# A change to a kernel

A Trainium2 kernel in raw Bass. Each change is traced through the code before it is run; then its result is given, and at the end why.

## The inputs

From the reference program:

~~~python
D_MODEL = 1024
BATCH = 1
SEQ = 512
DEPTH = 1
DEC_BATCH = 8
DEC_SEQ = 4
PAST_LEN = 4096
PAGE_SIZE = 128
RET_HEADS = 4
RET_DK = 128
RET_DV = 128
GLA_HEADS = 4
GLA_DK = 64
GLA_DV = 128
GLA_GATE_RANK = 16
GLA_GATE_TAU = 16.0
D_FF = 2816
CONV_WIDTH = 3
CHUNK = 64
ROPE_BASE = 10000.0
EPS = 1e-6
SPLIT_SIZES = (RET_HEADS * RET_DK, RET_HEADS * RET_DK, RET_HEADS * RET_DV, RET_HEADS * RET_DV,
               GLA_HEADS * GLA_DK, GLA_HEADS * GLA_DK, GLA_HEADS * GLA_DV, GLA_HEADS * GLA_DV,
               GLA_GATE_RANK, D_MODEL, D_MODEL)
D_IN = (2 * RET_HEADS * RET_DK + 2 * RET_HEADS * RET_DV + 2 * GLA_HEADS * GLA_DK
        + 2 * GLA_HEADS * GLA_DV + GLA_GATE_RANK + 2 * D_MODEL)
kernel_name = 'hybrid_retention_gla_convffn_step'
_drawn_inputs = setup_inputs
def setup_inputs(seed: int = 0) -> dict:
    key = jax.random.key(seed)
    ks = jax.random.split(key, 24)
    f32 = jnp.float32
    def nrm(k, shape, scale):
        return jax.random.normal(k, shape, f32) * scale
    def gain(k, shape):
        return 1.0 + 0.02 * jax.random.normal(k, shape, f32)
    return {
        'x_prompt': nrm(ks[0], (BATCH, SEQ, D_MODEL), 1.0),
        'x_sample': nrm(ks[1], (DEC_BATCH, DEC_SEQ, D_MODEL), 1.0),
        'state_ret': nrm(ks[2], (DEPTH, DEC_BATCH, RET_HEADS, RET_DK, RET_DV), 0.3),
        'state_gla': nrm(ks[3], (DEPTH, DEC_BATCH, GLA_HEADS, GLA_DK, GLA_DV), 0.3),
        'cache_conv': nrm(ks[4], (DEPTH, DEC_BATCH, CONV_WIDTH - 1, D_FF), 1.0),
        'ln1': gain(ks[5], (DEPTH, D_MODEL)),
        'w_in': nrm(ks[6], (DEPTH, D_MODEL, D_IN), D_MODEL ** -0.5),
        'w_gate_up': nrm(ks[7], (DEPTH, GLA_GATE_RANK, GLA_HEADS * GLA_DK), GLA_GATE_RANK ** -0.5),
        'b_gate_up': nrm(ks[8], (DEPTH, GLA_HEADS * GLA_DK), 0.1),
        'g_ret': gain(ks[9], (DEPTH, RET_HEADS * RET_DV)),
        'g_gla': gain(ks[10], (DEPTH, GLA_HEADS * GLA_DV)),
        'w_ret_out': nrm(ks[11], (DEPTH, RET_HEADS * RET_DV, D_MODEL), (RET_HEADS * RET_DV) ** -0.5),
        'w_gla_out': nrm(ks[12], (DEPTH, GLA_HEADS * GLA_DV, D_MODEL), (GLA_HEADS * GLA_DV) ** -0.5),
        'w_o': nrm(ks[13], (DEPTH, D_MODEL, D_MODEL), D_MODEL ** -0.5),
        'ln2': gain(ks[14], (DEPTH, D_MODEL)),
        'w_up': nrm(ks[15], (DEPTH, D_MODEL, 2 * D_FF), D_MODEL ** -0.5),
        'conv_w': nrm(ks[16], (DEPTH, CONV_WIDTH, D_FF), CONV_WIDTH ** -0.5),
        'conv_b': nrm(ks[17], (DEPTH, D_FF), 0.02),
        'w_down': nrm(ks[18], (DEPTH, D_FF, D_MODEL), D_FF ** -0.5),
        'ln_f': gain(ks[19], (D_MODEL,)),
    }
def setup_inputs(seed=0):
    import zlib
    import numpy as np
    out = dict(_drawn_inputs(seed))
    spreads = {}
    factors = {'g_ret': 8.0, 'g_gla': 8.0, 'ln2': 2.74, 'conv_b': 5.473, 'ln_f': 2.84}
    for name, (base, spread) in spreads.items():
        noise = np.random.default_rng([zlib.crc32(name.encode()), seed]).standard_normal(out[name].shape)
        drawn = base * np.exp(spread * noise) if base else spread * noise
        out[name] = __import__('jax').numpy.asarray(drawn.astype(out[name].dtype))
    for name, factor in factors.items():
        out[name] = (out[name] * factor).astype(out[name].dtype)
    return out
~~~

## The kernel

This version passes the check below. Parts that the changes do not touch are left out, as marked.

~~~python
from contextlib import ExitStack
import numpy as np
import concourse.bass as bass
from concourse import mybir
F32 = mybir.dt.float32
F32R = mybir.dt.float32r
U32 = mybir.dt.uint32
ALU = mybir.AluOpType
ACT = mybir.ActivationFunctionType
P = 128
D_MODEL, SEQ, DEC_BATCH, DEC_SEQ, PAST_LEN = 1024, 512, 8, 4, 4096
HEADS, RET_DK, DV, GLA_DK, RANK = 4, 128, 128, 64, 16
D_FF, CONV_WIDTH, CHUNK, EPS = 2816, 3, 64, 1e-6
NS = DEC_BATCH * DEC_SEQ
NT = SEQ + NS
HALF = NT // 2
NJ = SEQ // P
NC = SEQ // CHUNK
KD = D_MODEL // P
KF = D_FF // P
UC = 256
EXT = 2 + SEQ + DEC_BATCH * (DEC_SEQ + 2)
CONV = EXT - 2
RQ, RK, RV, RG, GQ, GK, GV, GG, GA, MR = 0, 512, 1024, 1536, 2048, 2304, 2560, 3072, 3584, 3600
MG = MR + D_MODEL
HEAD_UNITS = [("gq", GQ), ("gk", GK), ("ga", GA), ("gv", GV), ("gv", GV + UC), ("rq", RQ), ("rq", RQ + UC),
              ("rk", RK), ("rk", RK + UC), ("rv", RV), ("rv", RV + UC), ("gg", GG), ("gg", GG + UC),
              ("rg", RG), ("rg", RG + UC)]
U_GATE = len(HEAD_UNITS)
U_WO = U_GATE + 12
U_UP = U_WO + 4
U_DOWN = U_UP + KF
U_END = U_DOWN + 12
V_LN1, V_LN2, V_LNF, V_GRET, V_GGLA, V_CW, V_CB = 0, 8, 16, 24, 28, 32, 32 + 3 * KF
NV = V_CB + KF
C1_ID, C1_ONE, C1_EPS, C1_N = 0, 128, 256, 264
C2_DS, C2_QD, C2_TL, C2_TLS, C2_BM, C2_U, C2_U4, C2_N = 0, 128, 256, 272, 276, 284, 412, 444
def constants():
# ... lines 39 to 43 left out
    c2 = np.zeros((P, C2_N), np.float64)
# ... lines 45 to 53 left out
        c2[:, C2_QD + NS * h:C2_QD + NS * (h + 1)] = gamma[h] ** (s % DEC_SEQ + 1)
        for t in range(NJ):
            c2[:, C2_TL + HEADS * t + h] = gamma[h] ** (SEQ - 1 - P * t - j) * scale
        c2[:NS, C2_TLS + h] = gamma[h] ** (DEC_SEQ - 1 - s % DEC_SEQ) * scale
        gap = np.arange(SEQ)[None, :] - j[:, None]
        decay[:, h] = np.where(gap >= 0, gamma[h] ** np.maximum(gap, 0) * scale, 0.0)
    c2[:NS, C2_BM:C2_BM + DEC_BATCH] = s[:, None] // DEC_SEQ == np.arange(DEC_BATCH)[None, :]
    c2[:, C2_U:C2_U + P] = chunk / 16.0
    c2[:NS, C2_U4:C2_U4 + NS] = same / 16.0
    half = RET_DK // 2
    inv = (10000.0 ** (-(np.arange(half, dtype=f) / f(half)).astype(np.float64))).astype(f)
    pos = np.concatenate([np.arange(SEQ), PAST_LEN + s % DEC_SEQ]).astype(f)
    ang = (inv[:, None] * pos[None, :]).astype(f).astype(np.float64)
    rope = np.stack([np.concatenate([np.cos(ang), np.cos(ang)]), np.concatenate([-np.sin(ang), np.sin(ang)])], 1)
    return c1, c2.astype(f), decay.astype(f), rope.astype(f)
def gamma4(h):
    return float((1.0 - 2.0 ** (-5.0 - h)) ** DEC_SEQ)
class Steps:
    def __init__(self, eng, sem):
        self.eng, self.sem, self.n, self.off = eng, sem, 0, 0
    def did(self, ins):
        ins.then_inc(self.sem, 1)
        self.n += 1
    def wait(self):
        self.eng.wait_ge(self.sem, self.off + self.n)
def aux_uses():
    names = ["ln1", ("x", NJ)] + [("x", j) for j in range(NJ)]
    names += [s[0] if len(s) == 1 and s[0] in ("rstd1", "vec", "cache") else s for s in middle_order() if s[0] in PSUM_STEPS]
    names += ["rstd2"] + [("tail", i) for i in range(3)] + [("y", m) for m in range(KD)] + ["rstdf"]
    return {n: k for k, n in enumerate(names)}
PSUM_STEPS = ("rstd1", "vec", "cache", "v", "z", "zs", "b", "kt", "gs", "gu", "go", "gw", "gn", "rk", "rs0", "rs1", "ro", "rw", "rp", "rn")
def middle_order():
    after = {
        (1, 0): [("vec",)], (1, 1): [("cache",)], (2, 1): [("sc",)], (3, 0): [("z",), ("zs",), ("la",)], (3, 1): [("v", 0)],
        (4, 0): [("v", 1)], (4, 1): [("b", 0), ("v", 2), ("ex", 0)],
        (5, 0): [("v", 3)], (5, 1): [("kt", 0), ("gs", 0), ("rope", 0)],
        (6, 0): [("gu", 0), ("gs", 1), ("rope", 1)], (6, 1): [("go", 0), ("gw", 0), ("rope", 2)],
        (7, 0): [("go", 1), ("gw", 1), ("b", 1), ("rope", 3)], (7, 1): [("ex", 1), ("rope", 4)],
# ... lines 92 to 104 left out
    order = [("n1",), ("sq1",), ("split", 1)]
    for u in range(U_GATE):
        for j in ((1,) if HEAD_UNITS[u][0] == "ga" else (0, 1)):
            order.append(("mt", u, j))
            if (u, j) == (0, 1):
                order.append(("rstd1",))
            if j == 1:
                order.append(("split", u + 2))
            order += after.get((u, j), [])
    return order
def build(nc, A, O):
    USE = aux_uses()
    ORDER = middle_order()
    ctx = ExitStack()
    base = (nc.sbuf_base + 31) // 32 * 32
    T = NT * 4
    def at(name, shape, off, dt=F32):
        return nc.alloc_sbuf_tensor_at(name, shape, dt, offset=base + off)
    UB = KD * UC * 4
# ... lines 124 to 140 left out
    R = o + T
# ... lines 142 to 144 left out
    vg_o = R + 12 * T
    VB = (NJ + 1) * HEADS * DV * 4
    vg = at("vg", [P, NJ, HEADS * DV], vg_o)
    vgs = at("vgs", [NS, HEADS * DV], vg_o + NJ * 2048)
    vr_o = vg_o + VB
    vr = at("vr", [P, NJ, HEADS * DV], vr_o)
    vrs = at("vrs", [NS, HEADS * DV], vr_o + NJ * 2048)
    C = vr_o + VB
# ... lines 153 to 160 left out
    gst = at("gst", [P, 2, NC, DV], g)
    az = at("az", [P, NJ, 256], g)
    azs = at("azs", [NS, 256], g + 4096); g += 8192
    s0g = at("s0g", [P, DEC_BATCH, DV], g); g += 4096
    ktn = at("ktn", [P, NJ, P], g); g += 2048
    kts = at("kts", [NS, P], g); g += 512
    gvm = at("gvm", [NS, DEC_BATCH, DV], g); g += 4096
    bcum, ebp, ebm, etl = (at(n, [P, NT], g + i * T) for i, n in enumerate(("bcum", "ebp", "ebm", "etl")))
    g += 4 * T
    o = C + 16 * T
    assert g + SEQ * 4 <= o
    vst = [at(f"vst{i}", [P, NT], o + i * T) for i in range(2)]
    dec = [at(f"dec{i}", [P, SEQ], (g, o)[i]) for i in range(2)]
# ... lines 174 to 177 left out
    swp, rsn = at("swp", [P, NT], o + T + 1024), at("rsn", [P, NT], o + 2 * T + 1024)
    o += 8192
    sqt, acc = at("sqt", [P, NT], o), at("acc", [P, NT], o + T)
    vrow = at("vrow", [NV, P], o + 2 * T)
    lnrow = at("lnrow", [KD, P], C + 16 * T)
    ln1 = at("ln1", [P, KD], C + 16 * T + 512)
    gsc = [at(f"gsc{i}", [P, NJ, P], o + i * T) for i in range(2)]
    gss = [at(f"gss{i}", [NS, NS], o + i * T + 2048) for i in range(2)]
    rsc = at("rsc", [P, 1280], o)
    RS0 = [0, 512, 896, 1152]
    mx = [at(f"mx{i}", [P, NT], o + i * T) for i in range(2)]
    o += 5120
    cosT, sinT = at("cosT", [P, NT], o), at("sinT", [P, NT], o + T)
    gsq, grs = at("gsq", [P, NT], o), at("grs", [P, NT], o + T)
    hsq = [sqt, gsq]
    o += 2 * T
    c2 = at("c2", [P, C2_N], o)
    o = (o + C2_N * 4 + 31) // 32 * 32
    pt = at("pt", [P, KF, 18], o)
    END = o + KF * 18 * 4
    assert base + END <= nc.sbuf_usable_end, (base + END, nc.sbuf_usable_end)
    rkn = at("rkn", [P, NJ, P], vg_o)
    rks = at("rks", [NS, P], vg_o + 2048)
    rvm = at("rvm", [NS, DEC_BATCH, DV], vg_o + 2560)
    rqs = at("rqs", [P, NS], vg_o + 6656)
    rss = at("rss", [NS, NS], vg_o + 6784)
    rst = at("rst", [P, DV], vg_o + 6912)
    mhi = at("mhi", [P, KD, NT], R, F32R)
    mlo = at("mlo", [P, KD, NT], R + KD * T, F32R)
    gsig = at("gsig", [P, 4, NT], vr_o)
# ... lines 208 to 224 left out
    def vec(i):
        return vecs[:, i:i + 1]
    mm = ctx.enter_context(nc.psum_tensor("mm", [P, 4, 512], F32))
    ax = ctx.enter_context(nc.psum_tensor("ax", [P, 4, 512], F32))
    def slot(j):
        return mm[:, 2 * j:2 * j + 2, 0:HALF]
    def halves(t):
        return t.rearrange("p (a b) -> p a b", a=2)
    def bank(name, b):
        return ax[:, 2 * (USE[name] % 2) + b, :]
    def bank2(name):
        k = 2 * (USE[name] % 2)
        return ax[:, k:k + 2, 0:HALF]
    def sem(name):
        return ctx.enter_context(nc.semaphore(name))
# ... lines 240 to 250 left out
    act_step, dve_step, pool_step = sem("act_step"), sem("dve_step"), sem("pool_step")
# ... lines 252 to 255 left out
    rstd_ready = sem("rstd_ready")
    ones_row, masks_clear = sem("ones_row"), sem("masks_clear")
    z_abs, ln_done, la_ready = sem("z_abs"), sem("ln_done"), sem("la_ready")
    b_gap, decays, qkd_ready = sem("b_gap"), sem("decays"), sem("qkd_ready")
    s0g_in, s0g_out, gst_out = map(sem, ("s0g_in", "s0g_out", "gst_out"))
    gvm_ready, rvm_ready = sem("gvm_ready"), sem("rvm_ready")
    osq_done, o_ready = sem("osq_done"), sem("o_ready")
    swapped, qk_ready = sem("swapped"), sem("qk_ready")
    dec_in = [sem(f"dec_in{i}") for i in range(2)]
    s0r_in = [sem(f"s0r_in{i}") for i in range(2)]
    s0r_out = [sem(f"s0r_out{i}") for i in range(2)]
    rst_out = sem("rst_out")
    silu_done, y_prod, y_hi, y_lo = map(sem, ("silu_done", "y_prod", "y_hi", "y_lo"))
# ... lines 269 to 275 left out
    def fills(j, u):
        return u + 1 if j == 1 or u < 2 else u
    F0 = [fills(j, U_GATE - 1) for j in range(2)]
    FW = [n + 16 for n in F0]
    FU = [n + 4 for n in FW]
    FD = [n + KF for n in FU]
    def aux_wait_filled(eng, name):
        k = USE[name]
        eng.wait_ge(aux_filled[k % 2], k // 2 + 1)
    def aux_wait_drained(eng, name):
        k = USE[name]
        eng.wait_ge(aux_drained[k % 2], k // 2 + 1)
    def aux_take(eng, name):
        k = USE[name]
        if k >= 2:
            eng.wait_ge(aux_drained[k % 2], k // 2)
    def filled_sem(name):
        return aux_filled[USE[name] % 2]
    def drained_sem(name):
        return aux_drained[USE[name] % 2]
    def gla_out(h):
        return gqk[:, h // 2 + 2 * (1 - h % 2), :]
    NORMS = [s for s in ORDER if s[0] in ("gn", "rn")]
    def normed(s):
        return gla_out(s[1]) if s[0] == "gn" else qk[:, s[1], :]
    def y_parts(n):
        h = n % HEADS
        return ysil[n % 2 + (0 if n < HEADS else 2)], (HEADS + h if n < HEADS else h), \
            ("gn", h) if n < HEADS else ("rn", h)
    def vdst(h):
        big, small = (vg, vgs) if h < HEADS else (vr, vrs)
        c = (h % HEADS) * DV
        return big[:, :, c:c + DV], small[:, c:c + DV]
    @block.sync
    def _(sp):
        sp.dma_start(c1[:, :], A["c1"]).then_inc(c1_in, 16)
        sp.dma_start(x_smp[:, :], A["x_sample"].rearrange("b t d -> (b t) d")).then_inc(x_in[NJ], 16)
        xp = A["x_prompt"][0].rearrange("(j p) d -> p j d", p=P)
        for j in range(NJ):
            sp.dma_start(x_nat[:, j, :], xp[:, j, :]).then_inc(x_in[j], 16)
        w_in = A["w_in"][0].rearrange("(k p) n -> p k n", p=P)
        w_o = A["w_o"][0].rearrange("(k p) n -> p k n", p=P)
        w_up = A["w_up"][0].rearrange("(k p) n -> p k n", p=P)
        w_down = A["w_down"][0].rearrange("(k p) n -> p k n", p=P)
        w_ret = A["w_ret_out"][0].rearrange("(k p) n -> p k n", p=P)
        w_gla = A["w_gla_out"][0].rearrange("(k p) n -> p k n", p=P)
        def load(s, free, first, second, n1=4, n2=4):
            if free is not None:
                if not isinstance(free, int):
                    free = sp.snap(free)
                sp.wait_ge(lo_ready, free)
            sp.dma_start(raw[s][:, 0:n1, :], first).then_inc(landed[s], 16)
            sp.dma_start(raw[s][:, n1:n1 + n2, :], second).then_inc(landed[s], 16)
        def cols(w, c):
            return w[:, 0:4, bass.ds(c, UC)], w[:, 4:8, bass.ds(c, UC)]
        for u, (_, c) in enumerate(HEAD_UNITS):
            load(u % 2, u - 1 if u >= 2 else None, *cols(w_in, c))
        with sp.Fori(1, 3) as it:
            for n in range(6):
                u, q, kind = U_GATE + n, n // 3, n % 3
                free = it * 6 + (u - 7)
                if kind == 0:
                    load(u % 2, free, *cols(w_in, it * 512 + (MR + UC * q - 512)))
                elif kind == 1:
                    load(u % 2, free, *cols(w_in, it * 512 + (MG + UC * q - 512)))
                else:
                    c = bass.ds(it * 512 + (UC * q - 512), UC)
                    load(u % 2, free, w_ret[:, :, c], w_gla[:, :, c])
        with sp.Fori(1, 3) as it:
            for n in range(2):
                u = U_WO + n
                load(u % 2, it * 2 + (u - 3), *cols(w_o, it * 512 + (UC * n - 512)))
        with sp.Fori(1, KF // 2 + 1) as it:
            load(U_UP % 2, it * 2 + (U_UP - 3), *cols(w_up, it * UC - UC))
            load((U_UP + 1) % 2, it * 2 + (U_UP - 2), *cols(w_up, it * UC + (D_FF - UC)))
        with sp.Fori(1, 3) as it:
            for n in range(6):
                u, q, part = U_DOWN + n, n // 3, n % 3
                c = bass.ds(it * 512 + (UC * q - 512), UC)
                k0, n2 = 8 * part, 4 if part < 2 else 2
                load(u % 2, it * 6 + (u - 7), w_down[:, k0:k0 + 4, c], w_down[:, k0 + 4:k0 + 4 + n2, c], 4, n2)
        aux_wait_drained(sp, ("tail", 2))
        sp.dma_start(O[6][0, 0], tail_nat[0:2, :]).then_inc(conv_out, 16)
        sp.dma_start(O[7][0].rearrange("b r d -> (b r) d"), tail_nat[2:18, :]).then_inc(conv_out, 16)
        yp = O[0][0].rearrange("(j p) d -> p j d", p=P)
        for n, j in enumerate((0, 2)):
            sp.wait_ge(y_done, n + 1)
            sp.dma_start(yp[:, j, :], y_nat[:, j, :]).then_inc(y_out, 16)
        sp.wait_ge(y_done, 3)
        sp.dma_start(O[1].rearrange("b t d -> (b t) d"), y_smp[:, :]).then_inc(y_out, 16)
        sp.wait_ge(conv_out, 32)
        sp.wait_ge(y_out, 48)
    @block.gpsimd
    def _(pool):
        def spread(out, v, h, ready):
            pool.tensor_tensor(out[:, :, :], v[:, h * DV:(h + 1) * DV].unsqueeze(1).to_broadcast([NS, DEC_BATCH, DV]),
                               c2[0:NS, C2_BM:C2_BM + DEC_BATCH].unsqueeze(2).to_broadcast([NS, DEC_BATCH, DV]),
                               ALU.mult).then_inc(ready, 1)
        for off, name, n in ((V_LN1, "ln1", KD), (V_LN2, "ln2", KD), (V_GRET, "g_ret", HEADS), (V_GGLA, "g_gla", HEADS),
                             (V_CB, "conv_b", KF)):
            pool.dma_start(vrow[off:off + n, :], A[name][0].rearrange("(r p) -> r p", p=P)).then_inc(vec_in, 16)
        pool.dma_start(vrow[V_LNF:V_LNF + KD, :], A["ln_f"].rearrange("(r p) -> r p", p=P)).then_inc(vec_in, 16)
        pool.dma_start(vrow[V_CW:V_CW + 3 * KF, :], A["conv_w"][0].rearrange("i (r p) -> (i r) p", p=P)).then_inc(vec_in, 16)
        pool.dma_start(cache[:, :], A["cache_conv"][0].rearrange("b r d -> (b r) d")).then_inc(cache_in, 16)
        pool.dma_start(c2[:, :], A["c2"]).then_inc(c2_in, 16)
        pool.dma_start(cosT[:, :], A["rope"][:, 0, :]).then_inc(rope_in, 16)
        pool.dma_start(sinT[:, :], A["rope"][:, 1, :]).then_inc(rope_in, 16)
# ... lines 383 to 386 left out
        for t in (*gsc, *gss):
            pool.memset(t[:], 0.0).then_inc(masks_clear, 1)
        for s in ORDER:
            if s[0] == "ex":
# ... lines 391 to 396 left out
                    pool.dma_start(dec[0][:, :], A["decay"][:, 0, :]).then_inc(dec_in[0], 16)
                pool.dma_start(s0g[:, :, :], A["state_gla"][0, :, 2 * p:2 * p + 2].rearrange("b r c v -> (r c) b v")
                               ).then_inc(s0g_in, 16)
                if p == 0:
                    pool.wait_ge(c2_in, 16)
                    aux_wait_drained(pool, ("v", 0))
                    spread(gvm, vgs, 0, gvm_ready)
            elif s[0] == "gu":
                aux_wait_drained(pool, s)
                p = s[1]
                pool.dma_start(O[4][0, 0, 2 * p:2 * p + 2].rearrange("r c v -> (r c) v"), gst[:, p, NC - 1, :]
                               ).then_inc(gst_out, 16)
            elif s[0] == "gw":
                h = s[1]
                if h + 1 < HEADS:
                    aux_wait_filled(pool, s)
                    aux_wait_drained(pool, ("v", h + 1))
                    spread(gvm, vgs, h + 1, gvm_ready)
                if h % 2 == 1:
                    aux_wait_drained(pool, s)
                    pool.dma_start(O[5][0, :, h - 1:h + 1].rearrange("b r c v -> (r c) b v"), s0g[:, :, :]
                                   ).then_inc(s0g_out, 16)
            elif s == ("v", 7):
                aux_wait_filled(pool, s)
                pool.dma_start(dec[1][:, :], A["decay"][:, 1, :]).then_inc(dec_in[1], 16)
            elif s == ("rk", 0):
                pool.wait_ge(qk_ready, 8)
                for h in range(2):
                    pool.dma_start(s0r[h][:, :, :], A["state_ret"][0, :, h].rearrange("b c v -> c b v")
                                   ).then_inc(s0r_in[h], 16)
                aux_wait_filled(pool, ("gw", 3))
                aux_wait_drained(pool, ("v", 4))
                spread(rvm, vrs, 0, rvm_ready)
            elif s[0] == "rw":
                h = s[1]
                if h + 1 < HEADS:
                    aux_wait_filled(pool, s)
                    aux_wait_drained(pool, ("v", HEADS + h + 1))
                    spread(rvm, vrs, h + 1, rvm_ready)
                aux_wait_drained(pool, s)
                pool.dma_start(O[3][0, :, h].rearrange("b c v -> c b v"), s0r[h % 2][:, :, :]
                               ).then_inc(s0r_out[h % 2], 16)
                if h + 2 < HEADS:
                    aux_wait_drained(pool, ("rs1", h))
                    pool.dma_start(dec[h % 2][:, :], A["decay"][:, h + 2, :]).then_inc(dec_in[h % 2], 16)
# ... lines 442 to 447 left out
        with pool.Fori(0, KF // 2) as i:
            for j in range(2):
# ... lines 450 to 454 left out
                pool.wait_ge(ext_prev, t + 1)
                pool.tensor_copy(pt[:, bass.ds(t, 1), 0:2], ext[:, SEQ:SEQ + 2].unsqueeze(1)).then_inc(pool_step, 1)
                pool.tensor_copy(pt[:, bass.ds(t, 1), 2:18].rearrange("p o (b t) -> p o b t", t=2),
                                 seqs[:, :, DEC_SEQ:DEC_SEQ + 2].unsqueeze(1)).then_inc(ext_saved, 1)
            for j in range(2):
                pool.wait_ge(gelu_done, i * 2 + j + 1)
# ... lines 461 to 467 left out
    def _(act):
        st = Steps(act, act_step)
        def run(out, in_, func, done, **kw):
            return act.activation(out, in_, func, **kw).then_inc(done, 1)
        def hi(u, s, landed_count, slot_free=None):
            act.wait_ge(landed[s], landed_count)
            if slot_free is not None:
                act.wait_ge(*slot_free)
            run(whi[s][:, :, :], raw[s][:, :, :], ACT.Copy, hi_ready)
# ... lines 477 to 482 left out
        def square(f, places):
            n = squares[0]
            if n > 1:
                act.wait_ge(acc_done, n - 1)
            run(places[n % 2][:, :], resid[:, f, :], ACT.Square, sq_done)
            squares[0] += 1
        squares = [0]
        def root(name, width):
            aux_wait_filled(act, name)
            run(halves(rstd[:, :]), bank2(name), ACT.Sqrt, drained_sem(name), scale=1.0 / width, bias=eps)
        norms = 0
        for s in ORDER:
# ... lines 495 to 527 left out
            elif k == "la":
# ... lines 529 to 535 left out
                st.did(act.activation(azs[:, :], azs[:, :], ACT.Exp, scale=-1.0))
                st.wait()
                run(az[:, :, :], az[:, :, :], ACT.Ln, ln_done, bias=1.0)
                run(azs[:, :], azs[:, :], ACT.Ln, ln_done, bias=1.0)
# ... lines 540 to 552 left out
            elif k == "kt":
                p = s[1]
                aux_wait_filled(act, s)
                if p == 1:
                    aux_wait_filled(act, ("gw", 1))
                st.did(act.activation(ktn[:, :, :], bank(s, 0).rearrange("p (j c) -> p j c", j=NJ), ACT.Copy))
                run(kts[:, :], bank(s, 1)[0:NS, 0:P], ACT.Copy, drained_sem(s))
            elif k == "go":
                h = s[1]
                aux_wait_filled(act, s)
                st.did(act.activation(gla_out(h)[:, 0:SEQ], bank(s, 0), ACT.Copy))
                run(gla_out(h)[:, SEQ:NT], bank(s, 1)[:, 0:NS], ACT.Copy, drained_sem(s))
            elif k in ("gsq", "rsq"):
# ... lines 566 to 655 left out
        def y_rows(q):
            for f in (2 * q, 2 * q + 1):
                aux_wait_filled(act, ("y", f))
                st.did(act.activation(y_nat[:, :, P * f:P * (f + 1)], bank(("y", f), 0).rearrange("p (j c) -> p j c", j=NJ),
                                      ACT.Copy))
                run(y_smp[:, P * f:P * (f + 1)], bank(("y", f), 1)[0:NS, 0:P], ACT.Copy, drained_sem(("y", f)))
        for q in range(4):
            for part in range(3):
# ... lines 664 to 675 left out
                if part == 0 and q == 0:
                    for i in range(3):
                        aux_wait_filled(act, ("tail", i))
                        t0, n = 8 * i, min(8, KF - 8 * i)
                        b = 2 * (USE[("tail", i)] % 2)
                        run(tail_nat[:, P * t0:P * (t0 + n)], ax[0:18, b:b + 2, :].rearrange("p a b -> p (a b)")[:, 0:P * n],
                            ACT.Copy, drained_sem(("tail", i)))
# ... lines 683 to 698 left out
    def _(dve):
        st = Steps(dve, dve_step)
        def lo(u, s, count):
            dve.wait_ge(hi_ready, count)
            dve.tensor_tensor(wlo[s][:, :, :], raw[s][:, :, :], whi[s][:, :, :].bitcast(F32), ALU.subtract
                              ).then_inc(lo_ready, 1)
        def scaled(out, j, count):
            dve.wait_ge(filled[j], count)
            dve.tensor_tensor(halves(out), slot(j), halves(rstd[:, :]), ALU.mult).then_inc(drained[j], 1)
        def inverse(out, name, done):
            aux_wait_drained(dve, name)
            dve.reciprocal(out, out).then_inc(done, 1)
        adds = [0]
        def add_square(out, places, first):
            n = adds[0]
            dve.wait_ge(sq_done, n + 1)
            if first:
                dve.tensor_copy(out[:, :], places[n % 2][:, :]).then_inc(acc_done, 1)
            else:
                dve.wait_ge(acc_done, n)
                dve.tensor_tensor(out[:, :], out[:, :], places[n % 2][:, :], ALU.add).then_inc(acc_done, 1)
            adds[0] += 1
# ... lines 721 to 729 left out
        for s in ORDER:
# ... lines 731 to 784 left out
            elif k == "la":
                dve.wait_ge(z_abs, 2)
                zb = 2 * (USE[("z",)] % 2)
                dve.tensor_scalar(la[:, :, :].rearrange("p (b j) c -> p b (j c)", b=2), ax[:, zb:zb + 2, :], 0.0, None,
                                  ALU.min).then_inc(drained_sem(("z",)), 1)
                dve.tensor_scalar(las[:, :], bank(("zs",), 0)[0:NS, 0:256], 0.0, None, ALU.min
                                  ).then_inc(drained_sem(("zs",)), 1)
                dve.wait_ge(ln_done, 2)
                aux_wait_drained(dve, ("zs",))
                aux_wait_drained(dve, ("z",))
                dve.tensor_tensor(la[:, :, :], la[:, :, :], az[:, :, :], ALU.subtract).then_inc(la_ready, 1)
                dve.tensor_tensor(las[:, :], las[:, :], azs[:, :], ALU.subtract).then_inc(la_ready, 1)
            elif k == "ex":
                p = s[1]
                aux_wait_drained(dve, ("b", p))
                if p == 1:
                    aux_wait_filled(dve, ("kt", 0))
                for a, b, c in ((0, SEQ, CHUNK), (SEQ, NT, DEC_SEQ)):
                    v = bcum[:, a:b].rearrange("p (n c) -> p n c", c=c)
# ... lines 804 to 809 left out
                dve.wait_ge(decays, p + 1)
                st.wait()
                st.did(dve.scalar_tensor_tensor(gqk[:, p, :], gqk[:, p, :], GLA_DK ** -0.5, ebp[:, :], op0=ALU.mult,
                                                op1=ALU.mult))
                st.did(dve.tensor_tensor(ebm[:, :], gqk[:, 2 + p, :], ebm[:, :], ALU.mult))
                dve.tensor_tensor(etl[:, :], gqk[:, 2 + p, :], etl[:, :], ALU.mult).then_inc(qkd_ready, 1)
            elif k == "gs":
                h = s[1]
                dve.wait_ge(masks_clear, 4)
                dve.wait_ge(c2_in, 16)
                aux_wait_filled(dve, s)
# ... lines 821 to 824 left out
                dve.copy_predicated(gss[h % 2][:, :], c2[0:NS, C2_U4:C2_U4 + NS].bitcast(U32), bank(s, 1)[0:NS, 0:NS]
                                    ).then_inc(drained_sem(s), 1)
            elif k == "gu":
                p = s[1]
                aux_wait_filled(dve, s)
                for c in range(NC):
                    new = bank(s, c % 2)[:, (c // 2) * DV:(c // 2 + 1) * DV]
                    if c == 0:
                        st.did(dve.tensor_copy(gst[:, p, 0, :], new))
                        continue
                    st.wait()
                    last = CHUNK * (c + 1) - 1
                    ins = dve.scalar_tensor_tensor(gst[:, p, c, :], gst[:, p, c - 1, :], ebp[:, last:last + 1], new,
# ... lines 838 to 840 left out
                    else:
                        ins.then_inc(drained_sem(s), 1)
            elif k == "gw":
                h = s[1]
# ... lines 845 to 847 left out
                st.did(dve.tensor_tensor(s0g[r, :, :], s0g[r, :, :], end, ALU.mult))
                st.wait()
                b = 2 * (USE[s] % 2)
                dve.tensor_tensor(s0g[r, :, :].rearrange("p (a b) v -> p a (b v)", a=2), ax[r, b:b + 2, :],
                                  s0g[r, :, :].rearrange("p (a b) v -> p a (b v)", a=2), ALU.add
                                  ).then_inc(drained_sem(s), 1)
            elif k in ("gn", "rn"):
                inverse(grs[:, :], s, dve_step)
                st.n += 1
                st.wait()
                h = s[1]
                norms += 1
                dve.scalar_tensor_tensor(normed(s), normed(s), vec((V_GGLA if k == "gn" else V_GRET) + h), grs[:, :],
                                         op0=ALU.mult, op1=ALU.mult).then_inc(o_ready, 1)
            elif k == "rope":
# ... lines 863 to 868 left out
                st.did(dve.tensor_tensor(qk[:, i, :], qk[:, i, :], cosT[:, :], ALU.mult))
                st.wait()
                dve.tensor_tensor(qk[:, i, :], qk[:, i, :], rsn[:, :], ALU.add).then_inc(qk_ready, 1)
            elif k == "rk":
                h = s[1]
                aux_wait_filled(dve, s)
                aux_wait_filled(dve, ("rp", h - 1) if h else ("gw", 3))
                tail = c2[:, C2_TL + h:C2_TL + 4 * NJ:HEADS].unsqueeze(2).to_broadcast([P, NJ, P])
                st.did(dve.tensor_tensor(rkn[:, :, :], bank(s, 0).rearrange("p (j c) -> p j c", j=NJ), tail, ALU.mult))
                dve.tensor_scalar(rks[:, :], bank(s, 1)[0:NS, 0:P], c2[0:NS, C2_TLS + h:C2_TLS + h + 1], None, ALU.mult
                                  ).then_inc(drained_sem(s), 1)
            elif k == "rs0":
                h = s[1]
                dve.wait_ge(dec_in[h % 2], 16 * (h // 2 + 1))
                aux_wait_filled(dve, s)
                aux_wait_filled(dve, ("ro", h - 1) if h else ("go", 3))
                st.did(dve.tensor_tensor(rsc[:, 0:SEQ], bank(s, 0), dec[h % 2][:, :], ALU.mult))
                dve.tensor_tensor(rsc[:, RS0[1]:RS0[2]], bank(s, 1)[:, 0:SEQ - P], dec[h % 2][:, 0:SEQ - P], ALU.mult
                                  ).then_inc(drained_sem(s), 1)
            elif k == "rs1":
                h = s[1]
# ... lines 890 to 893 left out
                dve.tensor_tensor(rss[:, :], bank(s, 1)[0:NS, 0:NS], c2[0:NS, C2_DS + NS * h:C2_DS + NS * (h + 1)],
                                  ALU.mult).then_inc(drained_sem(s), 1)
            elif k == "rw":
                h = s[1]
# ... lines 898 to 900 left out
                dve.scalar_tensor_tensor(t, t, gamma4(h), ax[:, b:b + 2, :], op0=ALU.mult, op1=ALU.add
                                         ).then_inc(drained_sem(s), 1)
            elif k == "y1":
                n = s[1]
# ... lines 905 to 908 left out
            elif k == "y2":
                n = s[1]
                t, y, _ = y_parts(n)
                dve.wait_ge(y_hi, n + 1)
                dve.tensor_tensor(ylo[:, y, :], t[:, :], yhi[:, y, :].bitcast(F32), ALU.subtract).then_inc(y_lo, 1)
        dve.wait_ge(rst_out, 16 * HEADS)
        with dve.Fori(0, 2) as it:
# ... lines 916 to 940 left out
        for n in range(4):
            u = U_WO + n
            for j in range(2):
# ... lines 944 to 948 left out
                dve.scalar_tensor_tensor(nlo[:, f, :], resid[:, f, :], vec(V_LN2 + f), nhi[:, f, :].bitcast(F32),
                                         op0=ALU.mult, op1=ALU.subtract).then_inc(n_lo, 1)
                add_square(acc, hsq, f == 0)
            lo(u + 2, u % 2, u + 3)
# ... lines 953 to 955 left out
        with dve.Fori(0, KF // 2) as i:
            st.off = i * 6
            for j in range(2):
# ... lines 959 to 971 left out
                st.did(dve.scalar_tensor_tensor(cb[:, 0:CONV], ext[:, 1:1 + CONV], vecs[:, bass.ds(t + (V_CW + KF), 1)],
                                                cb[:, 0:CONV], op0=ALU.mult, op1=ALU.add))
                st.wait()
                dve.scalar_tensor_tensor(cb[:, 0:CONV], ext[:, 2:2 + CONV], vecs[:, bass.ds(t + (V_CW + 2 * KF), 1)],
                                         cb[:, 0:CONV], op0=ALU.mult, op1=ALU.add).then_inc(conv_done, 1)
# ... lines 977 to 991 left out
        st.off, st.n = 0, st.n + 6 * (KF // 2 - 1)
# ... lines 993 to 1014 left out
    def _(pe):
        def product(j, s, jj, ks, xh, xl, first=True, last=True, ready=None):
            for n, (kw, kx) in enumerate(ks):
                if ready:
                    ready(kx)
                c = slice(P * jj, P * (jj + 1))
                wh, wl = whi[s][:, kw, c], wlo[s][:, kw, c]
                for m, (w, x) in enumerate(((wh, xh), (wh, xl), (wl, xh))):
                    for a in range(2):
                        ins = pe.matmul(mm[:, 2 * j + a, 0:HALF], w, x[:, kx, HALF * a:HALF * (a + 1)],
                                        start=first and n == 0 and m == 0, stop=last and n == len(ks) - 1 and m == 2)
            return ins
        every = [(k, k) for k in range(KD)]
        def small(out, w, x, start=True, stop=True, done=None):
            ins = pe.matmul(out, w, x, start=start, stop=stop, skip_group_check=True)
            if done is not None:
                ins.then_inc(done, 1)
        def turn(out, in_, done=None):
            ins = pe.transpose(out, in_, ident[0:in_.shape[0], 0:in_.shape[0]])
            if done is not None:
                ins.then_inc(done, 1)
        def turn_tokens(name, src):
            aux_take(pe, name)
            for j in range(NJ):
                turn(bank(name, 0)[:, P * j:P * (j + 1)], src[:, P * j:P * (j + 1)])
            turn(bank(name, 1)[0:NS, 0:P], src[:, SEQ:NT], filled_sem(name))
        def summed(name, sq):
            aux_take(pe, name)
            for a in range(2):
                small(bank(name, a)[:, 0:HALF], ones, sq[:, HALF * a:HALF * (a + 1)],
                      done=filled_sem(name) if a else None)
# ... lines 1046 to 1058 left out
        for s in ORDER:
            k = s[0]
            if k == "mt":
                _, u, j = s
                kind, n = HEAD_UNITS[u][0], fills(j, u)
                def ready_0(kx):
                    pe.wait_ge(n_lo, kx + 1)
                    if kx == 0:
                        pe.wait_ge(lo0_half, 1)
                    elif kx == 4:
                        pe.wait_ge(lo_ready, 1)
# ... lines 1070 to 1072 left out
                if n >= 2:
                    pe.wait_ge(drained[j], n - 1)
                product(j, u % 2, 0 if kind == "ga" else j, every, nhi, nlo, ready=ready).then_inc(filled[j], 1)
            elif k == "vec":
                pe.wait_ge(vec_in, 112)
# ... lines 1078 to 1123 left out
            elif k == "gu":
                p = s[1]
                aux_wait_drained(pe, ("kt", p))
                aux_wait_drained(pe, ("v", 2 * p))
                aux_wait_drained(pe, ("v", 2 * p + 1))
# ... lines 1129 to 1151 left out
                    t = slice(DEC_SEQ * b, DEC_SEQ * (b + 1))
                    small(bank(s, 1)[:, t], s0g[r, b, :], gqk[r, p, SEQ + DEC_SEQ * b:SEQ + DEC_SEQ * (b + 1)],
                          start=False, stop=b == DEC_BATCH - 1, done=filled_sem(s) if b == DEC_BATCH - 1 else None)
            elif k in ("gw", "rw"):
                h = s[1]
                if k == "gw":
                    o = slice(GLA_DK * (h % 2), GLA_DK * (h % 2) + GLA_DK)
                    pe.wait_ge(gvm_ready, h + 1)
                    keys, vm = kts[:, o], gvm
                else:
                    o = slice(0, P)
                    pe.wait_ge(rvm_ready, h + 1)
                    keys, vm = rks[:, :], rvm
                aux_take(pe, s)
                for a in range(2):
                    small(bank(s, a)[o, :], keys, vm[:, 4 * a:4 * (a + 1), :].rearrange("s b v -> s (b v)"),
                          done=filled_sem(s) if a else None)
            elif k in ("gn", "rn"):
                pe.wait_ge(osq_done, NORMS.index(s) + 1)
                summed(s, gsq)
            elif k == "rk":
                pe.wait_ge(qk_ready, 8)
# ... lines 1174 to 1202 left out
            elif k == "rp":
                h = s[1]
                aux_wait_drained(pe, ("rk", h))
                aux_take(pe, s)
                for j in range(NJ):
# ... lines 1208 to 1224 left out
        with pe.Fori(0, 2) as it:
            for n in range(2):
                u = U_WO + n
                pe.wait_ge(lo_ready, it * 2 + (u + 1))
                for j in range(2):
                    pe.wait_ge(drained[j], it * 2 + (FW[j] + n))
                    ready = (lambda kx: pe.wait_ge(m_lo, kx + 1)) if n == 0 and j == 0 else None
                    product(j, u % 2, j, every, mhi, mlo, ready=ready).then_inc(filled[j], 1)
        def up(i, first=False):
            def ready(kx):
                pe.wait_ge(n_lo, KD + kx + 1)
                if kx == KD - 1:
                    pe.wait_ge(acc_done, KD)
                    summed("rstd2", acc)
# ... lines 1239 to 1248 left out
        def turn_out(q):
            for f in (2 * q, 2 * q + 1):
                pe.wait_ge(fin_ready, f + 1)
                turn_tokens(("y", f), fin[f % 2])
        for q in range(4):
            for part in range(3):
# ... lines 1255 to 1257 left out
                for j in range(2):
                    if part == 0:
                        pe.wait_ge(drained[j], FD[j] + q)
                    ready = (lambda kx: pe.wait_ge(g_lo, kx + 1)) if q == 0 and j == 0 else None
                    ins = product(j, u % 2, j, ks, ghi, glo, first=part == 0, last=part == 2, ready=ready)
                    if part == 2:
# ... lines 1264 to 1268 left out
                if part == 0 and q == 0:
                    pe.wait_ge(ext_saved, KF)
                    for i in range(3):
                        name = ("tail", i)
# ... lines 1273 to 1284 left out
INPUTS = ["x_prompt", "x_sample", "state_ret", "state_gla", "cache_conv", "ln1", "w_in", "w_gate_up", "b_gate_up",
          "g_ret", "g_gla", "w_ret_out", "w_gla_out", "w_o", "ln2", "w_up", "conv_w", "conv_b", "w_down", "ln_f"]
OUTPUTS = [(1, SEQ, D_MODEL), (DEC_BATCH, DEC_SEQ, D_MODEL), (1, 1, HEADS, RET_DK, DV), (1, DEC_BATCH, HEADS, RET_DK, DV),
           (1, 1, HEADS, GLA_DK, DV), (1, DEC_BATCH, HEADS, GLA_DK, DV), (1, 1, CONV_WIDTH - 1, D_FF),
           (1, DEC_BATCH, CONV_WIDTH - 1, D_FF)]
def kernel(**inputs):
# ... lines 1291 to 1294 left out
    for name, a in [(n, inputs[n]) for n in INPUTS] + list(zip(("c1", "c2", "decay", "rope"), constants())):
        a = np.ascontiguousarray(a)
        arrays[f"in_{name}"] = a
        aps[name] = nc.dram_tensor(f"in_{name}", a.shape, mybir.dt.from_np(a.dtype), kind="ExternalInput").ap()
    outs = [nc.dram_tensor(f"out_{i}", shape, F32, kind="ExternalOutput").ap() for i, shape in enumerate(OUTPUTS)]
# ... lines 1300 to 1303 left out
~~~

## The check

Each version is built for the chip and then run in the instruction-level simulator with its race detector on. The run must end, and the outputs must be finite and agree with the reference within bounds. A version can fail by a data race, a semaphore race, a deadlock, NaN or inf, wrong values, a read of memory that it has not written, or a refusal by the build. The simulator fills memory that was never written with NaN and refuses most reads of bytes that still belong to an earlier tile.

## Change 1, to the kernel above

~~~diff
--- before.py
+++ after.py
@@ -57,7 +57,7 @@
         c2[:NS, C2_TLS + h] = gamma[h] ** (DEC_SEQ - 1 - s % DEC_SEQ) * scale
         gap = np.arange(SEQ)[None, :] - j[:, None]
         decay[:, h] = np.where(gap >= 0, gamma[h] ** np.maximum(gap, 0) * scale, 0.0)
-    c2[:NS, C2_BM:C2_BM + DEC_BATCH] = s[:, None] // DEC_SEQ == np.arange(DEC_BATCH)[None, :]
+    c2[:3 * NS, C2_BM:C2_BM + DEC_BATCH] = np.tile(s[:, None] // DEC_SEQ == np.arange(DEC_BATCH)[None, :], (3, 1))
     c2[:, C2_U:C2_U + P] = chunk / 16.0
     c2[:NS, C2_U4:C2_U4 + NS] = same / 16.0
     half = RET_DK // 2
@@ -108,9 +108,12 @@
             order.append(("mt", u, j))
             if (u, j) == (0, 1):
                 order.append(("rstd1",))
-            if j == 1:
+            early = u < 2 or u >= 11
+            if j == 1 and early:
                 order.append(("split", u + 2))
             order += after.get((u, j), [])
+            if j == 1 and not early:
+                order.append(("split", u + 2))
     return order
 def build(nc, A, O):
     USE = aux_uses()
@@ -164,7 +167,7 @@
     s0g = at("s0g", [P, DEC_BATCH, DV], g); g += 4096
     ktn = at("ktn", [P, NJ, P], g); g += 2048
     kts = at("kts", [NS, P], g); g += 512
-    gvm = at("gvm", [NS, DEC_BATCH, DV], g); g += 4096
+    gvm = at("gvm", [3 * NS, DEC_BATCH, DV], g, F32R); g += 4096
     bcum, ebp, ebm, etl = (at(n, [P, NT], g + i * T) for i, n in enumerate(("bcum", "ebp", "ebm", "etl")))
     g += 4 * T
     o = C + 16 * T
@@ -181,6 +184,7 @@
     vrow = at("vrow", [NV, P], o + 2 * T)
     lnrow = at("lnrow", [KD, P], C + 16 * T)
     ln1 = at("ln1", [P, KD], C + 16 * T + 512)
+    o_sc = o
     gsc = [at(f"gsc{i}", [P, NJ, P], o + i * T) for i in range(2)]
     gss = [at(f"gss{i}", [NS, NS], o + i * T + 2048) for i in range(2)]
     rsc = at("rsc", [P, 1280], o)
@@ -194,11 +198,15 @@
     c2 = at("c2", [P, C2_N], o)
     o = (o + C2_N * 4 + 31) // 32 * 32
     pt = at("pt", [P, KF, 18], o)
-    END = o + KF * 18 * 4
+    k3 = at("k3", [3 * NS, P], o + KF * 18 * 4, F32R)
+    gv3 = at("gv3", [3 * NS, DV], o_sc + 2 * T, F32R)
+    END = o + KF * 18 * 4 + P * 4
     assert base + END <= nc.sbuf_usable_end, (base + END, nc.sbuf_usable_end)
     rkn = at("rkn", [P, NJ, P], vg_o)
     rks = at("rks", [NS, P], vg_o + 2048)
-    rvm = at("rvm", [NS, DEC_BATCH, DV], vg_o + 2560)
+    rvm = at("rvm", [3 * NS, DEC_BATCH, DV], vg_o + 2560, F32R)
+    rv3 = at("rv3", [3 * NS, DV], vg_o + 7424, F32R)
+    assert 7424 + DV * 4 <= VB
     rqs = at("rqs", [P, NS], vg_o + 6656)
     rss = at("rss", [NS, NS], vg_o + 6784)
     rst = at("rst", [P, DV], vg_o + 6912)
@@ -259,6 +267,7 @@
     b_gap, decays, qkd_ready = sem("b_gap"), sem("decays"), sem("qkd_ready")
     s0g_in, s0g_out, gst_out = map(sem, ("s0g_in", "s0g_out", "gst_out"))
     gvm_ready, rvm_ready = sem("gvm_ready"), sem("rvm_ready")
+    k3_high, k3_ready = sem("k3_high"), sem("k3_ready")
     osq_done, o_ready = sem("osq_done"), sem("o_ready")
     swapped, qk_ready = sem("swapped"), sem("qk_ready")
     dec_in = [sem(f"dec_in{i}") for i in range(2)]
@@ -367,10 +376,22 @@
         sp.wait_ge(y_out, 48)
     @block.gpsimd
     def _(pool):
-        def spread(out, v, h, ready):
-            pool.tensor_tensor(out[:, :, :], v[:, h * DV:(h + 1) * DV].unsqueeze(1).to_broadcast([NS, DEC_BATCH, DV]),
-                               c2[0:NS, C2_BM:C2_BM + DEC_BATCH].unsqueeze(2).to_broadcast([NS, DEC_BATCH, DV]),
+        st = Steps(pool, pool_step)
+        def spread(out, v3, v, h, ready):
+            x = v[:, h * DV:(h + 1) * DV]
+            st.did(pool.tensor_copy(v3[0:NS, :], x))
+            st.did(pool.tensor_copy(v3[2 * NS:3 * NS, :], x))
+            st.wait()
+            st.did(pool.tensor_tensor(v3[NS:2 * NS, :], x, v3[0:NS, :].bitcast(F32), ALU.subtract))
+            st.wait()
+            pool.tensor_tensor(out[:, :, :], v3[:, :].bitcast(F32).unsqueeze(1).to_broadcast([3 * NS, DEC_BATCH, DV]),
+                               c2[0:3 * NS, C2_BM:C2_BM + DEC_BATCH].unsqueeze(2).to_broadcast([3 * NS, DEC_BATCH, DV]),
                                ALU.mult).then_inc(ready, 1)
+        def key_low(step, keys, n):
+            pool.wait_ge(k3_high, n)
+            aux_wait_drained(pool, step)
+            pool.tensor_tensor(k3[2 * NS:3 * NS, :], keys[:, :], k3[0:NS, :].bitcast(F32), ALU.subtract
+                               ).then_inc(k3_ready, 1)
         for off, name, n in ((V_LN1, "ln1", KD), (V_LN2, "ln2", KD), (V_GRET, "g_ret", HEADS), (V_GGLA, "g_gla", HEADS),
                              (V_CB, "conv_b", KF)):
             pool.dma_start(vrow[off:off + n, :], A[name][0].rearrange("(r p) -> r p", p=P)).then_inc(vec_in, 16)
@@ -400,7 +421,9 @@
                 if p == 0:
                     pool.wait_ge(c2_in, 16)
                     aux_wait_drained(pool, ("v", 0))
-                    spread(gvm, vgs, 0, gvm_ready)
+                    spread(gvm, gv3, vgs, 0, gvm_ready)
+            elif s[0] == "kt":
+                key_low(s, kts, s[1] + 1)
             elif s[0] == "gu":
                 aux_wait_drained(pool, s)
                 p = s[1]
@@ -411,7 +434,7 @@
                 if h + 1 < HEADS:
                     aux_wait_filled(pool, s)
                     aux_wait_drained(pool, ("v", h + 1))
-                    spread(gvm, vgs, h + 1, gvm_ready)
+                    spread(gvm, gv3, vgs, h + 1, gvm_ready)
                 if h % 2 == 1:
                     aux_wait_drained(pool, s)
                     pool.dma_start(O[5][0, :, h - 1:h + 1].rearrange("b r c v -> (r c) b v"), s0g[:, :, :]
@@ -419,20 +442,23 @@
             elif s == ("v", 7):
                 aux_wait_filled(pool, s)
                 pool.dma_start(dec[1][:, :], A["decay"][:, 1, :]).then_inc(dec_in[1], 16)
+            elif s[0] == "rk" and s[1] > 0:
+                key_low(s, rks, 2 + s[1] + 1)
             elif s == ("rk", 0):
                 pool.wait_ge(qk_ready, 8)
                 for h in range(2):
                     pool.dma_start(s0r[h][:, :, :], A["state_ret"][0, :, h].rearrange("b c v -> c b v")
                                    ).then_inc(s0r_in[h], 16)
                 aux_wait_filled(pool, ("gw", 3))
+                key_low(s, rks, 3)
                 aux_wait_drained(pool, ("v", 4))
-                spread(rvm, vrs, 0, rvm_ready)
+                spread(rvm, rv3, vrs, 0, rvm_ready)
             elif s[0] == "rw":
                 h = s[1]
                 if h + 1 < HEADS:
                     aux_wait_filled(pool, s)
                     aux_wait_drained(pool, ("v", HEADS + h + 1))
-                    spread(rvm, vrs, h + 1, rvm_ready)
+                    spread(rvm, rv3, vrs, h + 1, rvm_ready)
                 aux_wait_drained(pool, s)
                 pool.dma_start(O[3][0, :, h].rearrange("b c v -> c b v"), s0r[h % 2][:, :, :]
                                ).then_inc(s0r_out[h % 2], 16)
@@ -556,6 +582,8 @@
                 if p == 1:
                     aux_wait_filled(act, ("gw", 1))
                 st.did(act.activation(ktn[:, :, :], bank(s, 0).rearrange("p (j c) -> p j c", j=NJ), ACT.Copy))
+                st.did(act.activation(k3[0:NS, :], bank(s, 1)[0:NS, 0:P], ACT.Copy))
+                run(k3[NS:2 * NS, :], bank(s, 1)[0:NS, 0:P], ACT.Copy, k3_high)
                 run(kts[:, :], bank(s, 1)[0:NS, 0:P], ACT.Copy, drained_sem(s))
             elif k == "go":
                 h = s[1]
@@ -875,8 +903,10 @@
                 aux_wait_filled(dve, ("rp", h - 1) if h else ("gw", 3))
                 tail = c2[:, C2_TL + h:C2_TL + 4 * NJ:HEADS].unsqueeze(2).to_broadcast([P, NJ, P])
                 st.did(dve.tensor_tensor(rkn[:, :, :], bank(s, 0).rearrange("p (j c) -> p j c", j=NJ), tail, ALU.mult))
-                dve.tensor_scalar(rks[:, :], bank(s, 1)[0:NS, 0:P], c2[0:NS, C2_TLS + h:C2_TLS + h + 1], None, ALU.mult
-                                  ).then_inc(drained_sem(s), 1)
+                tail = c2[0:NS, C2_TLS + h:C2_TLS + h + 1]
+                st.did(dve.tensor_scalar(k3[0:NS, :], bank(s, 1)[0:NS, 0:P], tail, None, ALU.mult))
+                dve.tensor_scalar(k3[NS:2 * NS, :], bank(s, 1)[0:NS, 0:P], tail, None, ALU.mult).then_inc(k3_high, 1)
+                dve.tensor_scalar(rks[:, :], bank(s, 1)[0:NS, 0:P], tail, None, ALU.mult).then_inc(drained_sem(s), 1)
             elif k == "rs0":
                 h = s[1]
                 dve.wait_ge(dec_in[h % 2], 16 * (h // 2 + 1))
@@ -1155,16 +1185,16 @@
             elif k in ("gw", "rw"):
                 h = s[1]
                 if k == "gw":
-                    o = slice(GLA_DK * (h % 2), GLA_DK * (h % 2) + GLA_DK)
                     pe.wait_ge(gvm_ready, h + 1)
-                    keys, vm = kts[:, o], gvm
+                    pe.wait_ge(k3_ready, h // 2 + 1)
+                    vm = gvm
                 else:
-                    o = slice(0, P)
                     pe.wait_ge(rvm_ready, h + 1)
-                    keys, vm = rks[:, :], rvm
+                    pe.wait_ge(k3_ready, 2 + h + 1)
+                    vm = rvm
                 aux_take(pe, s)
                 for a in range(2):
-                    small(bank(s, a)[o, :], keys, vm[:, 4 * a:4 * (a + 1), :].rearrange("s b v -> s (b v)"),
+                    small(bank(s, a), k3[:, :], vm[:, 4 * a:4 * (a + 1), :].rearrange("s b v -> s (b v)"),
                           done=filled_sem(s) if a else None)
             elif k in ("gn", "rn"):
                 pe.wait_ge(osq_done, NORMS.index(s) + 1)
~~~

### Trace

1. The diff, in order.
 - `constants`: rows 0..95 of c2 columns 276..283 (`C2_BM`), formerly rows 0..31.
 - `middle_order`: `("split", u + 2)` moves behind `after.get((u, 1))` for u = 2..10.
 - `gvm`: [32,8,128] F32 becomes [96,8,128] F32R, 4096 bytes per partition as before.
 - `o_sc`, `k3` (96×128 F32R, after `pt`), `gv3` (at `o_sc + 2T`), `END` + 512, `rvm` as 96 rows, `rv3` at `vg_o + 7424`.
 - Semaphores `k3_high`, `k3_ready`.
 - Pool: `Steps` on `pool_step`, a new `spread`, and `key_low` in the kt and rk steps.
 - ACT kt and DVE rk: two more writes, into `k3`.
 - PE gw/rw: operands `k3` and `gvm`/`rvm`, output the whole bank.

2. Constants. `np.tile` of [32,8] by (3,1) gives [96,8]. The slice is [96,8]; columns 276..283 end before `C2_U` = 284 and begin after TLS, 272..275. The whole c2 is DMAed on 128 partitions, and Pool waits `c2_in` 16 before the first spread.

3. Arithmetic. The v3 rows are v_hi (0..31), v − v_hi (32..63), v_hi (64..95). The k3 rows are k_hi, k_hi, k_lo. A contraction over 96 gives k_hi·v_hi + k_hi·v_lo + k_lo·v_hi, the same three terms as `product`. The mask repeats three times, so each batch block gets its four tokens in all three groups. `rhs` is 4×128 = 512 columns, one bank. Only lo·lo and the rounding of the lows are lost, so the values hold.

4. Output rows for gw. Formerly `bank(s,a)[o,:]` with 64 rows; now M = 128, since k3 holds both heads' keys (2×64). Head h's keys sit in columns 64(h%2).., so its result lands in the same rows, and DVE reads `ax[r, b:b+2, :]`. The other half is finite and the step's printed read does not touch it. `aux_take` covers both banks, and `start=True` overwrites them.

5. Operand legality. Both matmul inputs are F32R, and each is written through an F32R view: ACT Copy or DVE tensor_scalar for k_hi, Pool for k_lo and gvm. Output starts are 0, 32 and 64, each with 32 partitions. The two SBUF inputs of each Pool op start at partition 0. Pool touches no PSUM: `key_low` reads `kts`/`rks` and `k3`, all SBUF. The PSUM reads by ACT and DVE are 4-byte.

6. Pool step counts. First spread: two copies bring n to 2, wait 2; the subtract makes 3, wait 3; then the mask product. Second spread: wait 5, then 6; the last one ends at 24. Does a later wait on `pool_step` assume a start at 0? The printed loop only increments it, on the first `pt` copy; lines 450-454 and 461-467 are left out. Outside `spread` no printed wait uses it, so the question stays open only in left-out lines.

7. v3 reuse. Spread h+1 overwrites v3, which spread h's product read. Pool first waits for gw(h) filled; PE's gw(h) waited `gvm_ready` h+1, which the product itself raised. That also covers gvm. The rw chain is the same through `rvm_ready`.

8. Bytes of gv3: `o_sc` + 4352..4864. `vrow` lies at exactly that offset. The wait for its DMA and its PE reading belong to `("vec",)`, after (1,0). gv3 is first written in `("ex", 0)`, after v(0) drained; v(0) is filled by PE later than vec, and the Trainium skill (TensorE) says matmuls complete in program order. The old data is therefore finished with. gsc/gss end at 2T = 4352, and so does acc: they touch but do not overlap.

9. Overlap of gv3 with rsc. rsc is 5120 bytes at `o_sc`, so elements 1088..1215 are gv3. RS0 places blocks at 896 and 1152, written by rs1; rs0 writes only 0..895. gv3's last reader is spread 3, raising `gvm_ready` to 4, which PE's gw(3) awaits. DVE's rk(0) waits for gw(3) filled, and rs1(0) waits on a PE fill issued after gw(3). The retention spreads use rv3 instead, so rsc and gv3 never live together.

10. rv3: `vg_o` + 7424..7936. rst ends at 6912 + 512 = 7424; rvm ends at 6656. It lies over vg, token block 3, columns 320..447. Its first write follows `aux_wait_filled(pool, ("gw", 3))`, the wait that already protected rvm over vg. `mlo` reaches `vg_o` + 8704, but DVE gets there only after rw(3) and `rst_out` 64; rw(3) needed `rvm_ready` 4, so spread 3 is over.

11. gvm and rvm on partitions 32..95. The byte ranges and their first and last uses in time are unchanged, so an alias spanning 128 partitions is protected as the first 32 were. Some aliases of gvm are in left-out lines.

12. k3 at first use, kt(0). ACT writes rows 0..31 (raising `act_step`), rows 32..63 (raising `k3_high` to 1), then kts (drained). Pool waits `k3_high` 1 and kt(0) drained. Is the first write covered? The Trainium skill (TensorE) calls ScalarE and VectorE queues strict FIFO, but that alone speaks of queue order. The kernel's ktn follows the same pattern: it raises only `act_step`, yet PE's gu uses it after `aux_wait_drained(pe, ("kt", p))`. That corroborates how the check orders completions on one engine. Pool then writes rows 64..95 and raises `k3_ready` to 1, which gw(0) and gw(1) await as h//2+1.

13. k3 reuse. kt(1): ACT waits for gw(1) filled before writing; PE had waited `k3_ready` 1, so Pool's read is past too. Pool's low write waits `k3_high` 2 and the drain. rk(0): DVE waits for gw(3) filled; PE there had `k3_ready` 2. The count rises to 3, matching `key_low(s, rks, 3)` and rw(0)'s 2+0+1. rk(3): DVE waits for rp(2) filled, which guarded rks against rw(2); counts reach 6 = 2+3+1. ACT's and DVE's increments of `k3_high` are separated by the gw(3) chain, so no wait can be met by the wrong engine.

14. rks and kts now have Pool as a reader. The next write follows a gw/rw fill that waited `k3_ready`, raised by that reader.

15. Deadlock through Pool. In kt(p) Pool waits only on ACT's kt; ACT's kt(1) waits for gw(1), whose spread Pool issued at gw(0), earlier in ORDER. At rk(0) Pool now waits for rk(0) drained: DVE needs rk(0) filled and gw(3), and neither needs rvm. rw(0) needs rvm, and comes later. No cycle.

16. The moved split. Take u = 5: all engines but SP walk ORDER; PE's `after[(5,1)]` steps precede mt(6,0), which uses split 6, done at the end of the u = 4 group. Split 7 now follows kt(0), gs(0), rope(0), still before mt(7,0). Counts in `hi` and `lo` are by unit, and splits keep their mutual order. SP's waits on `lo_ready` only fire later. Last moved trip, u = 10: split 12 follows its after steps, and mt(12,0) comes after u = 11. `aux_uses` filters out splits, so bank indices stay. Could a step have leaned on the split's `hi_ready` or filled wait for its own ordering? The printed la, ex, gs, gu and rope bodies carry their own waits; `middle_order` lines 92 to 104 and some step bodies are left out.

17. Space: k3 adds 512 bytes under the assert; offsets in lines 124-140 are left out, so the total cannot be formed.

18. Removed `o` in gw/rw: no printed later use there. DVE's rebound `tail` follows the rkn instruction that used the first value.

19. Weighing. No printed line yields a fault. The riskiest new access is gv3, over vrow and rsc; v(0) drained closes its front, and gw(3) filled through `gvm_ready` 4 its back. What remains is a race uncovered by the moved split, a hidden `pool_step` wait, or the space assert. The forecast is a pass.

Verdict before the run: it passes the check (chance of passing: 77 in 100).

### Result

The version was refused by the build.

~~~text
AssertionError: SBUF tensor k3_118 offset=228400 not aligned to 32
  line 1330, in kernel: build(nc, aps, outs)
  line 201, in build: k3 = at("k3", [3 * NS, P], o + KF * 18 * 4, F32R)
  line 125, in at: return nc.alloc_sbuf_tensor_at(name, shape, dt, offset=base + off)
~~~

## Trying a fix

The message names the SBUF tensor k3_118, offset 228400, which is not a multiple of 32: 228400 = 7137 × 32 + 16. `base` is rounded up to 32, and `o` is rounded just before `pt` is placed. `pt` takes `KF * 18 * 4` = 22 × 72 = 1584 bytes, or 49 × 32 + 16. The change's line `k3 = at("k3", [3 * NS, P], o + KF * 18 * 4, F32R)` starts `k3` at that bare end, 16 bytes off. Before the change nothing printed was placed there. A repair has to round the start up and count `END` from it. Rounding leaves `pt` where it was, so it is preferred to putting `k3` first. The new `gv3` (2T = 4352 past `o_sc`) and `rv3` (7424 past `vg_o`) add multiples of 32 to starts already in use.

~~~diff
--- before.py
+++ after.py
@@ -199,7 +199,8 @@
     o = (o + C2_N * 4 + 31) // 32 * 32
     pt = at("pt", [P, KF, 18], o)
-    k3 = at("k3", [3 * NS, P], o + KF * 18 * 4, F32R)
+    k3_o = (o + KF * 18 * 4 + 31) // 32 * 32
+    k3 = at("k3", [3 * NS, P], k3_o, F32R)
     gv3 = at("gv3", [3 * NS, DV], o_sc + 2 * T, F32R)
-    END = o + KF * 18 * 4 + P * 4
+    END = k3_o + P * 4
     assert base + END <= nc.sbuf_usable_end, (base + END, nc.sbuf_usable_end)
     rkn = at("rkn", [P, NJ, P], vg_o)
~~~

`k3` now starts at 228416 = 7138 × 32, so the alignment refusal goes away. `base + END` becomes 228928, 16 bytes more than the change asked for; 224 KiB is 229376, but `nc.sbuf_usable_end` is not printed, so the space assert remains a risk. No count or wait changes. The build stopped before any instruction was checked, so a hidden wait on `pool_step` or a race around `k3` could still show. A pass is more likely. Chance of passing: 75 in 100.

The patched version failed with a data race.

~~~text
RaceCondition: Serialization hazard (Pool instruction with Q7 core 4 writing SBUF partitions 64-79 then Pool instruction with Q7 core 0 writing SBUF partitions 64-79): the earlier instruction is Pool instruction #20 and engine Pool is only synchronized with Pool instructions through #18 when the current instruction issues; two Q7 cores both reading, or both writing, the same 16 SBUF partitions at the same time can corrupt data and hang the Pool engine (seen on trn2 hardware). Make the Pool engine wait for the earlier instruction's completion before it issues the current one.
Earlier instruction:
I-470 :  PL Memset out=[dt.float32@gsc1_106_set:[[512, 128], [1, 512]]] mode=Const constant=0  update:S[masks_clear]++1
Current instruction:
I-479 :  PL TensorCopy out=[dt.float32r@gv3_119_set+8192:[[128, 32], [1, 128]]] in=[dt.float32@vgs_69_set:[[512, 32], [1, 128]]]  update:S[pool_step]++1
~~~

### A second try, on top of the first

The first fault is gone: the build passed, and a race that it hid now shows. Q7 cores count from an operand's start partition. `memset` of `gsc1` (Pool #20) writes partitions 64-79 with core 4; the change's copy into `v3[2 * NS:3 * NS, :]` writes them with core 0. Pool is synchronized only through #18. `("ex", 0)` has no wait on `masks_clear`. The same slip stands elsewhere: the mask product, now over 96 partitions, writes 64-95 with cores 4 and 5, and `key_low` writes them with cores 0 and 1. After the first product, `("kt", 0)` waits only for ACT. Pool must await the memsets, then each product and each low write. Waiting inside `spread` and `key_low` covers every call, whatever the left-out part of ORDER.

~~~diff
--- before.py
+++ after.py
@@ -389,4 +389,5 @@
                                c2[0:3 * NS, C2_BM:C2_BM + DEC_BATCH].unsqueeze(2).to_broadcast([3 * NS, DEC_BATCH, DV]),
                                ALU.mult).then_inc(ready, 1)
+            pool.wait_ge(ready, h + 1)
         def key_low(step, keys, n):
             pool.wait_ge(k3_high, n)
@@ -394,4 +395,5 @@
             pool.tensor_tensor(k3[2 * NS:3 * NS, :], keys[:, :], k3[0:NS, :].bitcast(F32), ALU.subtract
                                ).then_inc(k3_ready, 1)
+            pool.wait_ge(k3_ready, n)
         for off, name, n in ((V_LN1, "ln1", KD), (V_LN2, "ln2", KD), (V_GRET, "g_ret", HEADS), (V_GGLA, "g_gla", HEADS),
                              (V_CB, "conv_b", KF)):
@@ -423,4 +425,5 @@
                     pool.wait_ge(c2_in, 16)
                     aux_wait_drained(pool, ("v", 0))
+                    pool.wait_ge(masks_clear, 4)
                     spread(gvm, gv3, vgs, 0, gvm_ready)
             elif s[0] == "kt":
~~~

Four memsets raise `masks_clear` to 4, product h raises its semaphore to h + 1, and `key_low` raises `k3_ready` to n. Each added wait is on an earlier Pool instruction, so it cannot deadlock. `st.wait()` already parts the copies and the subtract from the product, and all printed reads go by the home cores. The risks left are left-out `pool_step` waits, left-out Pool instructions, and a fault past the point reached so far; a pass is more likely. Chance of passing: 74 in 100.

The patched version passed the check.

The runs confirm both faults and the patched version passes; it was not run on a chip. The patch cures them and keeps the whole change. "Pool must await ... each low write" is too strong: `st.wait()` after the copies, which use the same cores 0 and 1, already comes before the next product. That wait is extra order, and none was tested alone. "Each product" is too strong as well. After the product that `("gw", 0)` issues, Pool's next compute work is in `("gw", 1)`, and there it first waits for gw(1) filled, which PE raises only after `gvm_ready` 2. Only the wait on `masks_clear` answers the pair that the run reported; the product waits answer pairs found by reading, such as the first product and the low write of `("kt", 0)`.

## Why change 1 failed

Two rules decide the case. In the passing kernel the sum `o + KF * 18 * 4` served only as `END`, a bound for an assert. No tensor began there, so its remainder did not matter. The padding that the repair adds belongs to no tensor.

The second is the Pool engine's, and the first hid it. The Q7 cores of a Pool compute instruction are counted from the start partition of each operand. The Trainium skill (GPSIMD) says that consecutive Pool instructions are no barrier between those cores. Before the change `spread` started every operand at partition 0, so each group of 16 partitions kept its core there and this hazard did not arise. The change starts Pool outputs at partitions 32 and 64.

The trace in hindsight. Step 17 treated placement as a question of the total alone: "offsets in lines 124-140 are left out, so the total cannot be formed." The remainder needed no hidden line, because `base` and `o` are both rounded to 32 in printed code. Steps 8 and 10 computed the starts of `gv3` and `rv3` for overlap and did not test them modulo 32.

Step 5 listed "Output starts are 0, 32 and 64, each with 32 partitions" and took that as legal. The count is false for the mask product, whose output starts at 0 and covers 96 partitions, so cores 4 and 5 write partitions 64-95. It did not ask which Q7 core serves an output that starts at 64, nor which core wrote those partitions last. Step 8 set `gsc` and `gv3` apart by bytes, but this hazard goes by partitions, so disjoint bytes do not close it. Step 12 followed `k3` through its waits and did not set Pool's low write beside the product that Pool issued before it.

Step 19's "No printed line yields a fault" is false on both counts. Its list of what remains names the space assert but not the start, and no order between Pool instructions.

To carry over. When a change places a tensor by hand, reduce its start modulo 32; an end that was only a bound for an assert need not be a legal start. When it changes the start partition or the number of partitions of a Pool operand, recount the Q7 cores. Where Pool work before or after it puts another core on the same 16 partitions, look for a wait that orders the two, directly or through another engine, even where the bytes are disjoint.
